# A change to a kernel

A Trainium2 kernel in raw Bass. Each change is traced through the code before it is run; then its result is given, and at the end why.

## The inputs

From the reference program:

~~~python
D_MODEL = 2048
BATCH = 1
SEQ = 256
DEPTH = 1
LRU_WIDTH = D_MODEL // 2
LRU_BLOCKS = 8
LRU_BLOCK = LRU_WIDTH // LRU_BLOCKS
CONV_WIDTH = 4
LRU_C = 8.0
ATTN_HEAD_DIM = 64
ATTN_Q_HEADS = (D_MODEL - LRU_WIDTH) // ATTN_HEAD_DIM
ATTN_KV_HEADS = 2
ATTN_GROUP = ATTN_Q_HEADS // ATTN_KV_HEADS
WINDOW = 128
ATTN_BLOCK = 128
ROPE_THETA = 500000.0
ROPE_DIM = ATTN_HEAD_DIM // 4
Q_WIDTH = ATTN_Q_HEADS * ATTN_HEAD_DIM
KV_WIDTH = ATTN_KV_HEADS * ATTN_HEAD_DIM
MIX_IN = 2 * LRU_WIDTH + Q_WIDTH + 2 * KV_WIDTH
MIX_WIDTH = LRU_WIDTH + Q_WIDTH
PEER_HEADS = 8
PEER_N_KEYS = 128
PEER_N_EXPERTS = PEER_N_KEYS * PEER_N_KEYS
PEER_QUERY_DIM = 256
PEER_HALF = PEER_QUERY_DIM // 2
PEER_TOPK = 16
PEER_TOKEN_CHUNK = 128
NORM_EPS = 1e-6
kernel_name = 'hymba_rglru_swa_sink_peer_adaln'
~~~

The reference program's inputs, by name, type and shape:

~~~text
x: float32 [1, 256, 2048]
c: float32 [1, 2048]
positions: int32 [1, 256]
w_ada: float32 [1, 2048, 12288]
b_ada: float32 [1, 12288]
norm1_g: float32 [1, 2048]
w_in: float32 [1, 2048, 3328]
conv_w: float32 [1, 4, 1024]
conv_b: float32 [1, 1024]
lru_gate_a_w: float32 [1, 8, 128, 128]
lru_gate_a_b: float32 [1, 1024]
lru_gate_x_w: float32 [1, 8, 128, 128]
lru_gate_x_b: float32 [1, 1024]
lru_lambda: float32 [1, 1024]
q_norm_g: float32 [1, 64]
k_norm_g: float32 [1, 64]
attn_sinks: float32 [1, 16]
out_norm_lru_g: float32 [1, 1024]
out_norm_attn_g: float32 [1, 1024]
w_out: float32 [1, 2048, 2048]
norm2_g: float32 [1, 2048]
peer_w_q: float32 [1, 2048, 2048]
peer_sub_keys: float32 [1, 8, 2, 128, 128]
peer_u: float32 [1, 16384, 2048]
peer_v: float32 [1, 16384, 2048]
~~~

## The kernel

This version passes the check below. Parts that the changes do not touch are left out, as marked.

~~~python
import itertools
import math
from contextlib import ExitStack
import numpy as np
import concourse.bass as bass
from concourse import mybir
P = 128
D = 2048
TOK = 256
KC = D // P
TT = TOK // P
LRU = 1024
LC = LRU // P
HD = 64
NQ, NKV = 16, 2
NQK = NQ + NKV
QKV = (NQ + 2 * NKV) * HD
ROT = 8
ROPE_THETA = 500000.0
PH = 8
NKEY = 128
TOPK = 16
EPS = 1e-6
ADA_GROUPS = 6
SH1, SC1, G1, SC2, SH2, G2 = range(ADA_GROUPS)
ADA_PARTS = (0, 1, 2, 4, 3, 5)
NEG = -1e30
GONE = -3e38
RECTS = [(0, 1, 16), (1, 1, 8), (2, 2, 5), (4, 4, 3), (8, 8, 1)]
NCAND = sum(r * c for _, r, c in RECTS)
WSLOTS = 4
ASLOTS = 4
ROWS = 8
PAIR_ROWS = 2 * TT * 2 * TOPK
COLS = {}
# ... lines 36 to 40 left out
NCOLS = _at
NROWV = 2 * HD + NQ
ALU = mybir.AluOpType
ACT = mybir.ActivationFunctionType
AX = mybir.AxisListType.X
# ... lines 46 to 48 left out
class Chain:
    def __init__(self, engine, sem):
        self.engine, self.sem, self.count = engine, sem, 0
    def mark(self, ins):
        ins.then_inc(self.sem, 1)
        self.count += 1
    def settle(self):
        if self.count:
            self.engine.wait_ge(self.sem, self.count)
    def restart(self):
        self.settle()
        self.engine.sem_clear(self.sem)
        self.count = 0
def pairs_before(u):
    return sum(len(unit_heads(w)[1]) // 2 for w in range(u))
def unit_heads(u):
    t, first, n = (0, 8 * u, 8) if u < 2 else (1, 4 * (u - 2), 4)
    heads = list(range(first, first + n, 2)) + list(range(first + 1, first + n, 2))
    return t, heads, P * (t + 1)
MIX_ORDER = list(range(LC, 2 * LC)) + list(range(LC))
UNITS = 6
FIRST_UNIT_CHUNK = 2
def build(nc, xT, cols, rowv, pos, w_ada, w_qkv, w_chunks, gates, keys, peer_u, peer_v, out):
    with ExitStack() as ctx:
        def sb(name, shape, dt=F32):
            return ctx.enter_context(nc.sbuf_tensor(name, shape, dt))
        def sem(name):
            return ctx.enter_context(nc.semaphore(name))
# ... lines 77 to 85 left out
        picks = sb("picks", [P, D])
# ... lines 87 to 97 left out
        def part(n):
            cut[0] += n
            assert cut[0] <= 6 * D
            return mixer[:, cut[0] - n:cut[0]]
# ... lines 102 to 116 left out
        def ring_row(slot):
            if slot < 6:
                return mixer[:, slot * D:(slot + 1) * D]
            return ada_ring[:, ASLOTS - 2 + slot - 6, :]
# ... lines 121 to 123 left out
        rinv = sb("rinv", [P, TOK])
# ... lines 125 to 130 left out
        def little(n, dt=F32):
            at[0] += n
            assert at[0] <= 560
            v = small[:, at[0] - n:at[0]]
            return v if dt == F32 else v.bitcast(dt)
# ... lines 136 to 149 left out
        qk_ms = little(NQK)
# ... lines 151 to 153 left out
        iota_c = little(NCAND)
        idx = [little(TT * TOPK, U32) for _ in range(2)]
        gsm = [little(TT * TOPK) for _ in range(2)]
# ... lines 157 to 160 left out
        tksum = little(TT)
        query_shift = little(2)
        tk = [0]
        def topk_part(n, dt=F32):
            tk[0] += n
            assert tk[0] <= D
            v = picks[:, tk[0] - n:tk[0]]
            return v if dt == F32 else v.bitcast(dt)
        sc_s = topk_part(2 * TT * NKEY)
        top_v = topk_part(2 * TT * TOPK).rearrange("p (a t k) -> p a t k", a=2, t=TT)
        top_i = topk_part(2 * TT * TOPK, U32).rearrange("p (a t k) -> p a t k", a=2, t=TT)
        top_f = topk_part(2 * TT * TOPK).rearrange("p (a t k) -> p a t k", a=2, t=TT)
        cand_s = topk_part(TT * NCAND).rearrange("p (t c) -> p t c", t=TT)
        cand_i = topk_part(TT * NCAND).rearrange("p (t c) -> p t c", t=TT)
        best_v = topk_part(TT * TOPK).rearrange("p (t k) -> p t k", t=TT)
        best_p = topk_part(TT * TOPK, U32).rearrange("p (t k) -> p t k", t=TT)
        best_e = topk_part(TT * TOPK).rearrange("p (t k) -> p t k", t=TT)
        best_f = topk_part(TT * TOPK).rearrange("p (t k) -> p t k", t=TT)
        hot = topk_part(TOPK * NCAND).rearrange("p (k c) -> p k c", k=TOPK)
        gate2 = picks[:, :]
        bank = [ctx.enter_context(nc.psum_tensor(f"bank{i}", [P, 512], F32)) for i in range(8)]
        X_BANK, Y_BANK, GATE_BANK, EVEN_BANK, ODD_BANK, PT_BANK, ADA_BANK, STAT_BANK = range(8)
# ... lines 183 to 193 left out
        s_dve, s_act = sem("s_dve"), sem("s_act")
# ... lines 195 to 206 left out
        s_qkms, s_qkroot, s_qk = sem("s_qkms"), sem("s_qkroot"), sem("s_qk")
# ... lines 208 to 218 left out
        s_qev, s_sps = sem("s_qev"), sem("s_sps")
        s_h2ps, s_h2tok = sem("s_h2ps"), sem("s_h2tok")
        s_bests, s_bexp, s_idx = sem("s_bests"), sem("s_bexp"), sem("s_idx")
# ... lines 222 to 225 left out
        s_g2ps, s_g2 = sem("s_g2ps"), sem("s_g2")
        s_x2ps, s_fin, s_out = sem("s_x2ps"), sem("s_fin"), sem("s_out")
        def col(name, k=None):
            a, b = COLS[name]
            return colv[:, a:b] if k is None else colv[:, a + k:a + k + 1]
        q_gain, k_gain, sink = rows[:, 0:HD], rows[:, HD:2 * HD], rows[:, 2 * HD:2 * HD + NQ]
        def spread(ap, n, axis):
            wide = ap.unsqueeze(axis)
            shape = list(wide.shape)
            shape[axis] = n
            return wide.broadcast_to(shape)
        def piece(stack, n):
            return stack[bass.ds(n, 1)].rearrange("a p n -> (a p) n")
        block = ctx.enter_context(nc.Block())
        @block.sync
        def _(sp):
# ... lines 242 to 269 left out
            for j in range(WSLOTS):
                sp.wait_ge(s_w_used, 3 * KC + j - WSLOTS + 1)
                sp.dma_start(w_ring[:, j, :], w_chunks[2 * KC + j]).then_inc(s_w[j], 16)
                if j == 1:
                    sp.dma_start(keysT[:, :, :], keys.rearrange("p (c n) -> p c n", c=2 * PH)).then_inc(s_keys, 16)
            for j in range(2):
                sp.wait_ge(s_ada_used, ADA_GROUPS * KC - ASLOTS + j + 1)
                sp.dma_start(ada_ring[:, j, :], w_chunks[2 * KC + WSLOTS + j]).then_inc(s_wx[j], 16)
            for j in range(KC - WSLOTS - 2):
                sp.wait_ge(s_w_used, 3 * KC + (j if j < WSLOTS else j + 2) + 1)
                sp.dma_start(w_ring[:, j % WSLOTS, :], w_chunks[2 * KC + WSLOTS + 2 + j]
                             ).then_inc(s_w[j % WSLOTS], 16)
# ... lines 282 to 288 left out
        def _(pool):
# ... lines 290 to 344 left out
            for k in range(KC):
                g.tensor_tensor(hT[:, k, :], hT[:, k, :], rinv[:, :], ALU.mult).then_inc(s_scaled, 1)
            with pool.Fori(0, PH // 2) as i:
                for local in range(PAIR_ROWS):
# ... lines 349 to 352 left out
                    if k == 0:
                        pool.wait_ge(s_idx, i * 2 * TT + parity * TT + t + 1)
                    pool.wait_ge(s_row_used, i * PAIR_ROWS + local + 1)
                    pool.wait_ge(s_hold, i * PAIR_ROWS + local + 1)
# ... lines 357 to 362 left out
        def _(pe):
            mm = nc.tensor.matmul
            def token_sums(dst, parts):
                for k, sq in enumerate(parts):
                    last = mm(dst[:, 0:TOK], ones[:, :], sq, start=(k == 0), stop=(k == len(parts) - 1))
                last.then_inc(s_stat, 1)
            def rows_of(columns_, banks, done):
                for k in range(KC):
                    last = mm(banks[k // 4][:, k % 4 * P:(k % 4 + 1) * P], columns_[:, k:k + 1].broadcast_to([P, P]),
                              ident[:, :], start=True, stop=True)
                    if k % 4 == 3:
                        last.then_inc(done, 1)
            def weight_chunk(dst, weights, src, ready=None, order=range(KC), between=None):
                tokens = src.shape[-1]
                for n, k in enumerate(order):
                    if between is not None and n == between[0]:
                        between[1]()
                    if ready is not None:
                        pe.wait_ge(ready[0], ready[1] + n + 1)
                    last = mm(dst[:, 0:tokens], weights[:, k * P:(k + 1) * P], src[:, k, :],
                              start=(n == 0), stop=(n == KC - 1))
                last.then_inc(s_w_used, 1)
# ... lines 385 to 412 left out
            def scores(u):
                t, heads, keys_n = unit_heads(u)
                pe.wait_ge(s_qkT, 5)
                if u:
                    pe.wait_ge(s_scS, 2 * u)
                for i, h in enumerate(heads):
                    o, at_ = h % 2, i % (len(heads) // 2) * keys_n
                    last = mm(bank[(EVEN_BANK, ODD_BANK)[o]][:, at_:at_ + keys_n],
                              qTr[o * HD:(o + 1) * HD, t, h // 2, :],
                              kTr[o * HD:(o + 1) * HD, h // (NQ // NKV), 0:keys_n], start=True, stop=True)
                last.then_inc(s_scps, 1)
# ... lines 424 to 449 left out
            def gates_of(c):
                if c == 0:
                    pe.wait_ge(s_gatew, 16)
                pe.wait_ge(s_conv, c + 1)
                if c:
                    pe.wait_ge(s_gev, 2 * c)
                for gate in range(2):
                    last = mm(bank[GATE_BANK][:, gate * TOK:(gate + 1) * TOK], gate_w[:, gate, c, :],
                              xconv[c % 2], start=True, stop=True)
                last.then_inc(s_gps, 1)
# ... lines 460 to 497 left out
            token_sums(bank[PT_BANK], [lru_sum[:, :], last_sq[:, TOK:2 * TOK]])
            with pe.Fori(0, KC // WSLOTS) as i:
                for j in range(WSLOTS):
                    pe.wait_ge(s_w[j], i * 16 + 16 * (2 * KC // WSLOTS + 1))
                    pe.wait_ge(s_x2, i * WSLOTS + j + 1)
                    weight_chunk(bank[j], w_ring[:, j, :], mixedT, (s_mix, 0) if j == 0 else None, MIX_ORDER)
            def peer_scores(head, turn, slot):
                for half in range(2):
                    if slot is None:
                        pe.wait_ge(s_wx[half], 16)
                        weights = ada_ring[:, half, :]
                    else:
                        pe.wait_ge(s_w[slot + half], turn * 16 + 16 * (3 * KC // WSLOTS + 1))
                        weights = w_ring[:, slot + half, :]
                    pe.wait_ge(s_qev, head * 2 + half - 1)
                    weight_chunk(bank[half], weights, hT)
                pe.wait_ge(s_bests, head)
                for half in range(2):
                    pe.wait_ge(s_qev, head * 2 + half + 1)
                    last = scores_half(half, keysT[:, bass.ds(head * 2 + half, 1), :].rearrange("p a n -> p (a n)"))
                last.then_inc(s_sps, 1)
            def scores_half(half, kt):
                for t in range(TT):
                    at_ = (half * TT + t) * P
                    last = mm(bank[2][:, at_:at_ + P], qpT[half][:, t * P:(t + 1) * P], kt, start=True, stop=True)
                return last
            pe.wait_ge(s_w[0], 16 * (3 * KC // WSLOTS + 1))
            pe.wait_ge(s_shift2, 1)
            weight_chunk(bank[0], w_ring[:, 0, :], h_wide, (s_amp, 1))
            pe.wait_ge(s_x2add, WSLOTS + KC)
            token_sums(bank[STAT_BANK], [sqsum[:, :]])
            pe.wait_ge(s_w[1], 16 * (3 * KC // WSLOTS + 1))
            weight_chunk(bank[1], w_ring[:, 1, :], h_wide)
            pe.wait_ge(s_keys, 16)
            for half in range(2):
                pe.wait_ge(s_qev, half + 1)
                last = scores_half(half, keysT[:, half, :])
            last.then_inc(s_sps, 1)
            for n in range(TT * 4):
                t, quarter = divmod(n, 4)
                dst = bank[(3, 4, 5, 7)[n % 4]]
                if n >= 4:
                    pe.wait_ge(s_h2tok, n - 3)
                if t == 0:
                    pe.wait_ge(s_h2, 4 * n + 4)
                for k in range(4):
                    last = nc.tensor.transpose(dst[:, k * P:(k + 1) * P],
                                               hT[:, quarter * 4 + k, t * P:(t + 1) * P], ident[:, :])
                last.then_inc(s_h2ps, 1)
            pe.wait_ge(s_h2tok, TT * 4)
            peer_scores(1, 0, 2)
            peer_scores(2, 0, None)
            with pe.Fori(1, 3) as i:
                for parity in range(2):
                    peer_scores(i * 2 + 1 + parity, i, 2 * parity)
            peer_scores(PH - 1, 3, 0)
            pe.wait_ge(s_bests, PH)
            for t in range(TT):
                if t:
                    pe.wait_ge(s_adacol, 4)
                    rows_of(ada_col[:, G2, :], bank[3:7], s_g2ps)
                    pe.wait_ge(s_g2, 4)
                for n in range(4):
                    dst = bank[((0, 1, 2, 7), (3, 4, 5, 6))[t][n]]
                    for k in range(4):
                        last = nc.tensor.transpose(dst[:, k * P:(k + 1) * P],
                                                   x2T[:, n * 4 + k, t * P:(t + 1) * P], ident[:, :])
                    last.then_inc(s_x2ps, 1)
        @block.scalar
        def _(act):
            fn = nc.scalar.activation
            own = Chain(act, s_act)
            act.wait_ge(s_cols, 16)
            fn(amp, col("c"), ACT.Tanh, scale=0.5).then_inc(s_silu, 1)
            own.mark(fn(lam_t[0], col("lam"), ACT.Abs))
            own.settle()
            fn(lam_t[0], lam_t[0], ACT.Exp, scale=-1.0).then_inc(s_lamexp, 1)
            act.wait_ge(s_xin, 16)
            for q in range(4):
# ... lines 577 to 581 left out
            def root(v):
                roots[0] += 1
                act.wait_ge(s_mean, roots[0])
                fn(v, v, ACT.Sqrt).then_inc(s_root, 1)
            root(rinv[:, :])
            for k in range(KC):
                act.wait_ge(s_scaled, k + 1)
                act.wait_ge(s_shift1, k + 1)
                act.wait_ge(s_scale1, k + 1)
                fn(hT[:, k, :], hT[:, k, :], ACT.Identity, bias=ada_col[:, SH1, k:k + 1], scale=amp[:, k:k + 1]
                   ).then_inc(s_h, 1)
            act.wait_ge(s_w_used, KC)
            for t in range(TT):
                for b, dst in ((2 * t, qS[:, t, 0:512]), (2 * t + 1, qS[:, t, 512:1024]), (4 + t, kvS[:, t, :])):
                    fn(dst, bank[b][:, 0:dst.shape[-1]], ACT.Copy).then_inc(s_qkvS, 1)
            def qk_transpose():
                act.wait_ge(s_qkTps, 1)
                for n, b in enumerate((EVEN_BANK, ODD_BANK, PT_BANK, STAT_BANK)):
                    fn(qTr[:, n // 2, n % 2 * 4:n % 2 * 4 + 4, :], bank[b][:, :].rearrange("p (h n) -> p h n", h=4),
                       ACT.Copy).then_inc(s_qkT, 1)
                fn(kTr, bank[ADA_BANK][:, :].rearrange("p (k n) -> p k n", k=NKV), ACT.Copy).then_inc(s_qkT, 1)
            def scores(u):
                _, heads, keys_n = unit_heads(u)
                act.wait_ge(s_shift, u + 1)
                v = probs[u % 2][:, 0:len(heads) * (keys_n + 1)].rearrange("p (h k) -> p h k", h=len(heads))
                for h in range(len(heads)):
                    fn(v[:, h, :], v[:, h, :], ACT.Exp, bias=mx[:, h:h + 1], accum_out=den[:, h:h + 1]
                       ).then_inc(s_exp, 1)
            def probs_out(u):
                for b in range(2):
                    act.wait_ge(s_PTps, 2 * u + b + 1)
                    if u >= 2 and b == 0:
                        act.wait_ge(s_pvps, u - 1)
                    fn(probsT[u % 2][:, b * 512:(b + 1) * 512], bank[(PT_BANK, STAT_BANK)[b]][:, :],
                       ACT.Copy).then_inc(s_PT, 1)
            def values_out(u):
                t, heads, _ = unit_heads(u)
                act.wait_ge(s_pvps, u + 1)
                pairs, first = len(heads) // 2, heads[0] // 2
                fn(mixedT[:, LC + first:LC + first + pairs, t * P:(t + 1) * P],
                   bank[ADA_BANK][:, 0:pairs * P].rearrange("p (h n) -> p h n", h=pairs),
                   ACT.Copy).then_inc(s_pv, 1)
            def gates_of(c):
                b = c % 2
                if c == 0:
                    act.wait_ge(s_lam, 1)
                if c >= 2:
                    act.wait_ge(s_lru, c - 1)
                act.wait_ge(s_gps, c + 1)
                fn(th_r[b], bank[GATE_BANK][:, 0:TOK], ACT.Tanh, bias=half_ab[:, c:c + 1], scale=0.5
                   ).then_inc(s_gev, 1)
                fn(th_i[b], bank[GATE_BANK][:, TOK:2 * TOK], ACT.Tanh, bias=half_xb[:, c:c + 1], scale=0.5
                   ).then_inc(s_gev, 1)
                act.wait_ge(s_gev, 2 * c + 1)
                fn(decay[b], th_r[b], ACT.Exp, bias=c4[:, c:c + 1], scale=c4[:, c:c + 1]).then_inc(s_decay, 1)
                fn(drive[b], th_r[b], ACT.Tanh, bias=c4[:, c:c + 1], scale=c4[:, c:c + 1]).then_inc(s_decay, 1)
            def input_scale(c):
                act.wait_ge(s_mag, c + 1)
                fn(drive[c % 2], drive[c % 2], ACT.Sqrt, scale=-1.0).then_inc(s_sqrt, 1)
            for c in range(LC):
                b = c % 2
                u = c - FIRST_UNIT_CHUNK
                if c < TT:
                    act.wait_ge(s_qkms, c + 1)
                    fn(qk_ms, qk_ms, ACT.Sqrt).then_inc(s_qkroot, 1)
                if u >= 0:
                    scores(u)
                act.wait_ge(s_w_used, KC + 2 * c + 1)
                if c >= 2:
                    act.wait_ge(s_conv, c - 1)
                elif c == 0:
                    act.wait_ge(s_const, 8)
                fn(xpad[b][:, 3:3 + TOK], bank[X_BANK][:, 0:TOK], ACT.Copy).then_inc(s_xev, 1)
                if c >= 2:
                    act.wait_ge(s_gps, c - 1)
                act.wait_ge(s_xev, c + 1)
                fn(xconv[b], xpad[b][:, 0:TOK], ACT.Identity, bias=col("conv_b", c), scale=col("conv_w", c)
                   ).then_inc(s_tap, 1)
                if c:
                    gates_of(c - 1)
                if u >= 0:
                    probs_out(u)
                if c:
                    input_scale(c - 1)
                if c == LC - 1:
                    gates_of(c)
                act.wait_ge(s_w_used, KC + 2 * c + 2)
                if c >= 2:
# ... lines 670 to 682 left out
            root(rinv[:, :])
            with act.Fori(0, KC // WSLOTS) as i:
                for j in range(WSLOTS):
                    act.wait_ge(s_x2, i * WSLOTS + j + WSLOTS + 1)
                    act.wait_ge(s_x2add, i * WSLOTS + j + 1)
                    fn(x2_squares[:, j * TOK:(j + 1) * TOK].unsqueeze(1), x2T[:, bass.ds(i * WSLOTS + j, 1), :], ACT.Square
                       ).then_inc(s_x2sq, 1)
            root(rinv[:, :])
            act.wait_ge(s_adacol, 3)
            for k in range(KC):
                act.wait_ge(s_scaled, KC + k + 1)
                fn(hT[:, k, :], hT[:, k, :], ACT.Identity, bias=ada_col[:, SH2, k:k + 1]).then_inc(s_h2, 1)
            def queries(head):
                for half in range(2):
                    act.wait_ge(s_w_used, head * 2 + half + 3 * KC + 1)
                    if half == 0:
                        act.wait_ge(s_sps, head)
                    fn(qpT[half][:, :], bank[half][:, 0:TOK], ACT.Copy).then_inc(s_qev, 1)
            def best_exp(head):
                act.wait_ge(s_bests, head + 1)
                fn(best_e, best_e, ACT.Exp).then_inc(s_bexp, 1)
            def expert_gelu(head, t):
                act.wait_ge(s_row_used, head * (2 * TT * TOPK) + t * 2 * TOPK + TOPK + ROWS)
                fn(gel, dots, ACT.Gelu_apprx_tanh).then_inc(s_gelu, 1)
            for n in range(TT * 4):
                t, quarter = divmod(n, 4)
                act.wait_ge(s_h2ps, n + 1)
                fn(h2tok[:, t, quarter * 512:(quarter + 1) * 512], bank[(3, 4, 5, 7)[n % 4]][:, :], ACT.Copy
                   ).then_inc(s_h2tok, 1)
            best_exp(0)
            def head_step(head, more):
                if more:
                    queries(head + 1)
                else:
                    for n in range(4):
                        act.wait_ge(s_g2ps, n + 1)
                        fn(gate2[:, n * 512:(n + 1) * 512], bank[3 + n][:, :], ACT.Copy).then_inc(s_g2, 1)
                expert_gelu(head, 0)
                if more:
                    best_exp(head + 1)
                expert_gelu(head, 1)
            with act.Fori(0, PH - 1) as head:
                head_step(head, True)
            head_step(PH - 1, False)
        @block.vector
        def _(dve):
            v = nc.vector
            own = Chain(dve, s_dve)
            def link(ins):
                own.mark(ins)
                own.settle()
            dve.sem_inc(s_x2, WSLOTS)
            dve.sem_inc(s_row_used, ROWS)
            v.memset(ones[:, :], 1.0).then_inc(s_ones, 1)
            for b in range(2):
                own.mark(v.memset(xpad[b][:, 0:3], 0.0))
            for j in range(ROT):
                own.mark(v.memset(invf[:, j:j + 1], float(np.float32(ROPE_THETA ** (-j / ROT)))))
            dve.wait_ge(s_cols, 16)
            dve.wait_ge(s_silu, 1)
            link(v.scalar_tensor_tensor(silu_c, amp, 1.0, col("c"), ALU.add, ALU.mult))
            v.tensor_scalar(silu_c, silu_c, 0.5, None, ALU.mult).then_inc(s_silu, 1)
            gained_bias = ada_col[:, SC1, :]
            link(v.scalar_tensor_tensor(gained_bias, col("b_ada")[:, SC1 * KC:(SC1 + 1) * KC], 1.0, col("norm1_g"),
                                        ALU.add, ALU.mult))
            for n in range(4):
                dve.wait_ge(s_rowps, n + 1)
                v.tensor_copy(silu_row[:, n * 512:(n + 1) * 512], bank[n][:, :]).then_inc(s_row_ready, 1)
            def ada_product(slot, dst):
                v.tensor_tensor_reduce(ada_ring[:, slot, :], ada_ring[:, slot, :], silu_row[:, :], 1.0, 0.0,
                                       ALU.mult, ALU.add, dst).then_inc(s_ada_used, 1)
            def ada_piece(n):
                g, k = divmod(n, KC)
                dve.wait_ge(s_ada[n % ASLOTS], 16 * (n // ASLOTS + 1))
                ada_product(n % ASLOTS, ada_col[:, g, k:k + 1])
                if k == KC - 1:
                    dve.wait_ge(s_ada_used, n + 1)
                    v.tensor_tensor(ada_col[:, g, :], ada_col[:, g, :], col("b_ada")[:, g * KC:(g + 1) * KC], ALU.add
                                    ).then_inc(s_adacol, 1)
                    dve.wait_ge(s_adacol, g - G1 + 1)
            means = [0]
            def mean(dst, src, n):
                means[0] += 1
                dve.wait_ge(s_stat, means[0])
                v.tensor_scalar(dst, src[:, 0:TOK], 1.0 / n, EPS, ALU.mult, ALU.add).then_inc(s_mean, 1)
            def invert(dst, n):
                dve.wait_ge(s_root, n)
                v.reciprocal(dst, dst).then_inc(s_inv, 1)
                dve.wait_ge(s_inv, n)
            def gain_and_scale(gain, g):
                v.scalar_tensor_tensor(amp, ada_col[:, g, :], 1.0, col(gain), ALU.add, ALU.mult).then_inc(s_amp, 1)
            dve.wait_ge(s_row_ready, 4)
            dve.wait_ge(s_pos, 16)
# ... lines 776 to 791 left out
            link(v.tensor_scalar(zz, z, 2.0, None, ALU.add))
            link(v.reciprocal(zz, zz))
            link(v.tensor_tensor(z, z, zz, ALU.mult))
            link(v.tensor_tensor(zz, z, z, ALU.mult))
            link(v.tensor_scalar(s, zz, 1.0 / 17, None, ALU.mult))
            for odd in (15, 13, 11, 9, 7, 5, 3):
                link(v.scalar_tensor_tensor(s, s, 1.0 / odd, zz, ALU.add, ALU.mult))
            link(v.scalar_tensor_tensor(s, s, 1.0, z, ALU.add, ALU.mult))
            link(v.tensor_scalar(b1, col("lam"), -1.0, 0.0, ALU.mult, ALU.max))
            link(v.scalar_tensor_tensor(s, s, 2.0, b1, ALU.mult, ALU.add))
            own.mark(v.tensor_scalar(half_ab, col("gate_a_b"), 0.5, None, ALU.mult))
            own.mark(v.tensor_scalar(half_xb, col("gate_x_b"), 0.5, None, ALU.mult))
            own.settle()
            v.tensor_scalar(c4, s, -4.0, None, ALU.mult).then_inc(s_lam, 1)
            dve.wait_ge(s_sin, 2)
            link(v.tensor_tensor(cos_t, cos_t, cos_t, ALU.mult))
            link(v.tensor_scalar(cos_t, cos_t, -2.0, 1.0, ALU.mult, ALU.add))
            mean(rinv[:, :], bank[STAT_BANK], D)
            invert(rinv[:, :], 1)
            with dve.Fori(0, KC // 2) as i:
                for j in range(0, ASLOTS, 2):
                    for n in (j, j + 1):
                        dve.wait_ge(s_ada[n], i * 16 + 16)
                        ada_product(n, ada_dot[:, n:n + 1])
                    dve.wait_ge(s_ada_used, i * ASLOTS + j + 2)
                    k = bass.ds(i * 2 + j // 2, 1)
                    v.tensor_scalar(ada_col[:, SH1, k], ada_dot[:, j:j + 1],
                                    col("b_ada")[:, bass.ds(i * 2 + j // 2 + SH1 * KC, 1)], None, ALU.add
                                    ).then_inc(s_shift1, 1)
                    v.tensor_scalar(amp[:, k], ada_dot[:, j + 1:j + 2], col("norm1_g")[:, k], gained_bias[:, k],
                                    ALU.mult, ALU.add).then_inc(s_scale1, 1)
            def qk_norm(t):
                dve.wait_ge(s_qkvS, 3 * (t + 1))
                dve.wait_ge(s_rows, 16)
                q = qS[:, t, :].rearrange("p (h d) -> p h d", h=NQ)
                k = kvS[:, t, 0:P].rearrange("p (h d) -> p h d", h=NKV)
                sq = qk_square.rearrange("p (h d) -> p h d", h=NQK)
                own.mark(v.tensor_tensor(sq[:, 0:NQ, :], q, q, ALU.mult))
                own.mark(v.tensor_tensor(sq[:, NQ:NQK, :], k, k, ALU.mult))
                own.settle()
                link(v.tensor_reduce(qk_ms, sq, AX, ALU.add))
                v.tensor_scalar(qk_ms, qk_ms, 1.0 / HD, EPS, ALU.mult, ALU.add).then_inc(s_qkms, 1)
                dve.wait_ge(s_qkroot, t + 1)
                link(v.reciprocal(qk_ms, qk_ms))
                sides = ((q, NQ, qk_ms[:, 0:NQ], q_gain), (k, NKV, qk_ms[:, NQ:NQK], k_gain))
                for x, n, r, _ in sides:
                    own.mark(v.tensor_tensor(x, x, spread(r, HD, 2), ALU.mult))
                own.settle()
                for x, n, _, gain in sides:
                    own.mark(v.tensor_tensor(x, x, spread(gain, n, 1), ALU.mult))
                own.settle()
                sin, cos = sin_t[:, t * ROT:(t + 1) * ROT], cos_t[:, t * ROT:(t + 1) * ROT]
                places = []
                for x, n, base in ((q, NQ, 0), (k, NKV, 4 * NQ * ROT)):
                    tmp = qk_square[:, base:base + 4 * n * ROT].rearrange("p (a h d) -> p a h d", a=4, h=n)
                    places.append((x, tmp))
                    for a, (half, w) in enumerate(((0, cos), (1, sin), (1, cos), (0, sin))):
                        own.mark(v.tensor_tensor(tmp[:, a], x[:, :, half * ROT:(half + 1) * ROT],
                                                 spread(w, n, 1), ALU.mult))
                own.settle()
                for x, tmp in places:
                    own.mark(v.tensor_tensor(x[:, :, 0:ROT], tmp[:, 0], tmp[:, 1], ALU.subtract))
                    own.mark(v.tensor_tensor(x[:, :, ROT:2 * ROT], tmp[:, 2], tmp[:, 3], ALU.add))
                own.settle()
                for u in range(2):
                    last = v.tensor_copy(kdup[:, t, :, u, :], k)
                    if u == 0:
                        own.mark(last)
                own.settle()
                last.then_inc(s_qk, 1)
            def softmax(u):
                t, heads, keys_n = unit_heads(u)
                n = len(heads)
                pr = probs[u % 2][:, 0:n * (keys_n + 1)].rearrange("p (h k) -> p h k", h=n)
                if u >= 2:
                    dve.wait_ge(s_PTps, 2 * (u - 1))
                for o in range(2):
                    own.mark(v.tensor_copy(pr[:, o * n // 2:(o + 1) * n // 2, keys_n:keys_n + 1],
                                           sink[:, heads[0] + o:heads[0] + n:2].unsqueeze(2)))
                dve.wait_ge(s_scps, u + 1)
                for o, b in enumerate((EVEN_BANK, ODD_BANK)):
                    v.scalar_tensor_tensor(pr[:, o * n // 2:(o + 1) * n // 2, 0:keys_n],
                                           bank[b][:, :].rearrange("p (h k) -> p h k", h=n // 2), HD ** -0.5,
                                           spread(mask[t], n // 2, 1), ALU.mult, ALU.add).then_inc(s_scS, 1)
                own.settle()
                dve.wait_ge(s_scS, 2 * u + 2)
                link(v.tensor_reduce(mx[:, 0:n], pr, AX, ALU.max))
                v.tensor_scalar(mx[:, 0:n], mx[:, 0:n], -1.0, None, ALU.mult).then_inc(s_shift, 1)
                mid_piece()
                dve.wait_ge(s_exp, 2 * pairs_before(u + 1))
                link(v.reciprocal(den[:, 0:n], den[:, 0:n]))
                v.tensor_tensor(pr[:, :, 0:keys_n], pr[:, :, 0:keys_n], spread(den[:, 0:n], keys_n, 2),
                                ALU.mult).then_inc(s_prob, 1)
            pieces = iter(range(2 * KC, ADA_GROUPS * KC))
            def mid_piece():
                for n in itertools.islice(pieces, 1):
                    ada_piece(n)
            def convolve(c):
                b = c % 2
                dve.wait_ge(s_tap, c + 1)
                taps = [colv[:, COLS["conv_w"][0] + k * LC + c:COLS["conv_w"][0] + k * LC + c + 1] for k in range(4)]
                for k in range(1, 4):
                    ins = v.scalar_tensor_tensor(xconv[b], xpad[b][:, k:k + TOK], taps[k], xconv[b],
                                                 ALU.mult, ALU.add)
                    if k < 3:
                        link(ins)
                ins.then_inc(s_conv, 1)
            def magnitude(c):
                b = c % 2
                dve.wait_ge(s_decay, 2 * c + 2)
                link(v.tensor_tensor(bscan, decay[b], decay[b], ALU.mult))
                v.scalar_tensor_tensor(drive[b], bscan, 1.0, drive[b], ALU.add, ALU.mult).then_inc(s_mag, 1)
                dve.wait_ge(s_mag, c + 1)
                link(v.scalar_tensor_tensor(bscan, th_i[b], 1.0, xconv[b], ALU.add, ALU.mult))
            def recurrence(c):
                b = c % 2
                dve.wait_ge(s_sqrt, c + 1)
                link(v.scalar_tensor_tensor(bscan, bscan, 0.5, drive[b], ALU.mult, ALU.mult))
                link(v.tensor_tensor_scan(mixedT[:, c, :], decay[b], bscan, 0.0, ALU.mult, ALU.add))
                dve.wait_ge(s_yev, c + 1)
                v.tensor_tensor(mixedT[:, c, :], mixedT[:, c, :], ysil[b], ALU.mult).then_inc(s_lru, 1)
            for c in range(LC):
                u = c - FIRST_UNIT_CHUNK
                if c < TT:
                    qk_norm(c)
                    mid_piece()
                if u >= 0:
                    softmax(u)
                convolve(c)
                mid_piece()
                if c:
                    magnitude(c - 1)
                mid_piece()
                if c:
                    recurrence(c - 1)
                mid_piece()
            magnitude(LC - 1)
            mean(sqsum[:, :], bank[STAT_BANK], LRU)
            recurrence(LC - 1)
            invert(sqsum[:, :], 2)
            for k in MIX_ORDER:
                if k == 0:
                    mean(rinv[:, :], bank[PT_BANK], LRU)
                    invert(rinv[:, :], 3)
                v.scalar_tensor_tensor(mixedT[:, k, :], mixedT[:, k, :], col("out_g", k),
                                       (rinv if k < LC else sqsum)[:, :], ALU.mult, ALU.mult).then_inc(s_mix, 1)
            gain_and_scale("norm2_g", SC2)
            dve.wait_ge(s_amp, 1)
            for c in range(KC):
# ... lines 941 to 945 left out
                dve.wait_ge(s_x2, WSLOTS + c + 1)
                v.tensor_scalar(hT[:, c, :], x2T[:, c, :], amp[:, c:c + 1], None, ALU.mult).then_inc(s_amp, 1)
                mid_piece()
                mid_piece()
            mean(rinv[:, :], bank[STAT_BANK], D)
            invert(rinv[:, :], 4)
            for half in range(2):
# ... lines 953 to 955 left out
                v.tensor_scalar(qpT[half][:, :], qpT[half][:, :], query_shift[:, half:half + 1], None, ALU.add
                                ).then_inc(s_qev, 1)
            def top16(values_, src, at_):
                for j in range(len(src)):
                    own.mark(v.max(values_[j][:, 0:8], src[j]))
                own.settle()
                for j in range(len(src)):
                    own.mark(v.max_index(at_[j][:, 0:8], values_[j][:, 0:8], src[j]))
                own.settle()
                for j in range(len(src)):
                    own.mark(v.match_replace(src[j], values_[j][:, 0:8], src[j], GONE))
                own.settle()
                for j in range(len(src)):
                    own.mark(v.max(values_[j][:, 8:16], src[j]))
                own.settle()
                for j in range(len(src)):
                    own.mark(v.max_index(at_[j][:, 8:16], values_[j][:, 8:16], src[j]))
                own.settle()
            def select(head, parity):
                dve.wait_ge(s_sps, head + 1)
                link(v.tensor_copy(sc_s, bank[2][:, :]))
                for t in range(TT):
                    top16([top_v[:, a, t, :] for a in range(2)],
                          [sc_s[:, (a * TT + t) * NKEY:(a * TT + t + 1) * NKEY] for a in range(2)],
                          [top_i[:, a, t, :] for a in range(2)])
                    own.mark(v.tensor_scalar(top_f[:, 0, t], top_i[:, 0, t], float(NKEY), None, ALU.mult))
                    own.mark(v.tensor_copy(top_f[:, 1, t], top_i[:, 1, t]))
                    for dst, src in ((cand_s, top_v), (cand_i, top_f)):
                        off = 0
                        for i0, r, n in RECTS:
                            own.mark(v.tensor_tensor(
                                dst[:, t, off:off + r * n].rearrange("p (r n) -> p r n", r=r),
                                spread(src[:, 0, t, i0:i0 + r], n, 2), spread(src[:, 1, t, 0:n], r, 1), ALU.add))
                            off += r * n
                        own.settle()
                    top16([best_v[:, t, :]], [cand_s[:, t, :]], [best_p[:, t, :]])
                    shifted = v.tensor_tensor(best_e[:, t, :], best_v[:, t, :],
                                              best_v[:, t, 0:1].broadcast_to([P, TOPK]), ALU.subtract)
                    if t == TT - 1:
                        shifted.then_inc(s_bests, 1)
                    else:
                        own.mark(shifted)
                    link(v.tensor_copy(best_f[:, t, :], best_p[:, t, :]))
                    link(v.tensor_tensor(hot, spread(best_f[:, t, :], NCAND, 2), spread(iota_c, TOPK, 1),
                                         ALU.is_equal))
                    link(v.tensor_tensor(hot, hot, spread(cand_i[:, t, :], TOPK, 1), ALU.mult))
                    if t == TT - 1:
                        dve.wait_ge(s_bests, head + 1)
                    link(v.tensor_reduce(best_v[:, t, :], hot, AX, ALU.add))
                    v.tensor_copy(idx[parity][:, t * TOPK:(t + 1) * TOPK], best_v[:, t, :]).then_inc(s_idx, 1)
                dve.wait_ge(s_bexp, head + 1)
                link(v.tensor_reduce(tksum, best_e, AX, ALU.add))
                link(v.reciprocal(tksum, tksum))
                link(v.tensor_tensor(gsm[parity].rearrange("p (t k) -> p t k", t=TT), best_e,
                                     spread(tksum, TOPK, 2), ALU.mult))
            def experts(i, parity, t):
                base = (parity * TT + t) * 2 * TOPK
                for k in range(TOPK):
                    local = base + k
                    dve.wait_ge(s_row[local % ROWS], i * (16 * PAIR_ROWS // ROWS) + 16 * (local // ROWS + 1))
                    v.tensor_tensor_reduce(ring_row(local % ROWS), ring_row(local % ROWS), h2tok[:, t, :], 1.0, 0.0,
                                           ALU.mult, ALU.add, dots[:, k:k + 1]).then_inc(s_row_used, 1)
                dve.wait_ge(s_gelu, i * 2 * TT + parity * TT + t + 1)
                link(v.tensor_tensor(wgt, gel, gsm[parity][:, t * TOPK:(t + 1) * TOPK], ALU.mult))
                for k in range(TOPK):
                    local = base + TOPK + k
                    dve.wait_ge(s_row[local % ROWS], i * (16 * PAIR_ROWS // ROWS) + 16 * (local // ROWS + 1))
                    dve.wait_ge(s_row_used, i * PAIR_ROWS + local + ROWS)
                    v.scalar_tensor_tensor(peer[:, t, :], ring_row(local % ROWS), wgt[:, k:k + 1], peer[:, t, :],
                                           ALU.mult, ALU.add).then_inc(s_row_used, 1)
            def head_pair(i, more):
                experts(i, 0, 0)
                select(i * 2 + 1, 1)
                experts(i, 0, 1)
                experts(i, 1, 0)
                if more:
                    select(i * 2 + 2, 0)
                else:
                    finish(0)
                experts(i, 1, 1)
            def finish(t):
                dve.wait_ge(s_g2, 4)
                dve.wait_ge(s_row_used, ROWS + PH * TT * 2 * TOPK - (TT - 1 - t) * 2 * TOPK)
                for n in range(4):
                    cols_ = slice(n * 512, (n + 1) * 512)
                    link(v.tensor_tensor(peer[:, t, cols_], peer[:, t, cols_], gate2[:, cols_], ALU.mult))
                    dve.wait_ge(s_x2ps, 4 * t + n + 1)
                    v.tensor_tensor(peer[:, t, cols_], peer[:, t, cols_],
                                    bank[((0, 1, 2, 7), (3, 4, 5, 6))[t][n]][:, :], ALU.add).then_inc(s_fin, 1)
            dve.wait_ge(s_const, 9)
            select(0, 0)
            dve.wait_ge(s_h2tok, TT * 4)
            own.restart()
            with dve.Fori(0, PH // 2 - 1) as i:
                head_pair(i, True)
                own.restart()
            head_pair(PH // 2 - 1, False)
            finish(1)
def kernel(**inputs):
    import concourse.bacc as bacc
    from concourse.bass_utils import run_bass_kernel_spmd
    a = {n: np.asarray(x) for n, x in inputs.items()}
    def columns(v):
        return v.reshape(-1, P).T
    w_in = a["w_in"][0]
    halves = w_in[:, 0:2 * LRU].reshape(KC, P, 2, LC, P)
    ada = a["w_ada"][0].T.reshape(ADA_GROUPS, KC, P, D)
    def chunks(w):
        return w.reshape(KC, P, -1, P).transpose(2, 1, 0, 3).reshape(-1, P, D)
# ... lines 1065 to 1085 left out
    for name, x in arrays.items():
        x = np.ascontiguousarray(x)
        sent[f"in_{name}"] = x
        args.append(nc.dram_tensor(f"in_{name}", x.shape, mybir.dt.from_np(x.dtype), kind="ExternalInput").ap())
    result = nc.dram_tensor("result", (TOK, D), F32, kind="ExternalOutput").ap()
# ... lines 1091 to 1094 left out
~~~

## The check

Each version is built for the chip and then run in the instruction-level simulator with its race detector on. The run must end, and the outputs must be finite and agree with the reference within bounds. A version can fail by a data race, a semaphore race, a deadlock, NaN or inf, wrong values, a read of memory that it has not written, or a refusal by the build. The simulator fills memory that was never written with NaN and refuses most reads of bytes that still belong to an earlier tile.

## Change 1, to the kernel above

~~~diff
--- before.py
+++ after.py
@@ -511,7 +511,7 @@
                         weights = w_ring[:, slot + half, :]
                     pe.wait_ge(s_qev, head * 2 + half - 1)
                     weight_chunk(bank[half], weights, hT)
-                pe.wait_ge(s_bests, head)
+                pe.wait_ge(s_bests, head * TT)
                 for half in range(2):
                     pe.wait_ge(s_qev, head * 2 + half + 1)
                     last = scores_half(half, keysT[:, bass.ds(head * 2 + half, 1), :].rearrange("p a n -> p (a n)"))
@@ -551,7 +551,7 @@
                 for parity in range(2):
                     peer_scores(i * 2 + 1 + parity, i, 2 * parity)
             peer_scores(PH - 1, 3, 0)
-            pe.wait_ge(s_bests, PH)
+            pe.wait_ge(s_bests, PH * TT)
             for t in range(TT):
                 if t:
                     pe.wait_ge(s_adacol, 4)
@@ -600,6 +600,9 @@
                     fn(qTr[:, n // 2, n % 2 * 4:n % 2 * 4 + 4, :], bank[b][:, :].rearrange("p (h n) -> p h n", h=4),
                        ACT.Copy).then_inc(s_qkT, 1)
                 fn(kTr, bank[ADA_BANK][:, :].rearrange("p (k n) -> p k n", k=NKV), ACT.Copy).then_inc(s_qkT, 1)
+            def qk_root(t):
+                act.wait_ge(s_qkms, t + 1)
+                fn(qk_ms, qk_ms, ACT.Sqrt).then_inc(s_qkroot, 1)
             def scores(u):
                 _, heads, keys_n = unit_heads(u)
                 act.wait_ge(s_shift, u + 1)
@@ -641,9 +644,8 @@
             for c in range(LC):
                 b = c % 2
                 u = c - FIRST_UNIT_CHUNK
-                if c < TT:
-                    act.wait_ge(s_qkms, c + 1)
-                    fn(qk_ms, qk_ms, ACT.Sqrt).then_inc(s_qkroot, 1)
+                if c == 0:
+                    qk_root(0)
                 if u >= 0:
                     scores(u)
                 act.wait_ge(s_w_used, KC + 2 * c + 1)
@@ -657,6 +659,8 @@
                 act.wait_ge(s_xev, c + 1)
                 fn(xconv[b], xpad[b][:, 0:TOK], ACT.Identity, bias=col("conv_b", c), scale=col("conv_w", c)
                    ).then_inc(s_tap, 1)
+                if c == 0:
+                    qk_root(1)
                 if c:
                     gates_of(c - 1)
                 if u >= 0:
@@ -698,9 +702,9 @@
                     if half == 0:
                         act.wait_ge(s_sps, head)
                     fn(qpT[half][:, :], bank[half][:, 0:TOK], ACT.Copy).then_inc(s_qev, 1)
-            def best_exp(head):
-                act.wait_ge(s_bests, head + 1)
-                fn(best_e, best_e, ACT.Exp).then_inc(s_bexp, 1)
+            def best_exp(head, t):
+                act.wait_ge(s_bests, head * TT + t + 1)
+                fn(best_e[:, t, :], best_e[:, t, :], ACT.Exp, accum_out=tksum[:, t:t + 1]).then_inc(s_bexp, 1)
             def expert_gelu(head, t):
                 act.wait_ge(s_row_used, head * (2 * TT * TOPK) + t * 2 * TOPK + TOPK + ROWS)
                 fn(gel, dots, ACT.Gelu_apprx_tanh).then_inc(s_gelu, 1)
@@ -709,18 +713,19 @@
                 act.wait_ge(s_h2ps, n + 1)
                 fn(h2tok[:, t, quarter * 512:(quarter + 1) * 512], bank[(3, 4, 5, 7)[n % 4]][:, :], ACT.Copy
                    ).then_inc(s_h2tok, 1)
-            best_exp(0)
+            for t in range(TT):
+                best_exp(0, t)
             def head_step(head, more):
                 if more:
                     queries(head + 1)
-                else:
-                    for n in range(4):
-                        act.wait_ge(s_g2ps, n + 1)
-                        fn(gate2[:, n * 512:(n + 1) * 512], bank[3 + n][:, :], ACT.Copy).then_inc(s_g2, 1)
-                expert_gelu(head, 0)
-                if more:
-                    best_exp(head + 1)
-                expert_gelu(head, 1)
+                for t in range(TT):
+                    expert_gelu(head, t)
+                    if more:
+                        best_exp(head + 1, t)
+                    elif t == 0:
+                        for n in range(4):
+                            act.wait_ge(s_g2ps, n + 1)
+                            fn(gate2[:, n * 512:(n + 1) * 512], bank[3 + n][:, :], ACT.Copy).then_inc(s_g2, 1)
             with act.Fori(0, PH - 1) as head:
                 head_step(head, True)
             head_step(PH - 1, False)
@@ -806,20 +811,25 @@
             dve.wait_ge(s_sin, 2)
             link(v.tensor_tensor(cos_t, cos_t, cos_t, ALU.mult))
             link(v.tensor_scalar(cos_t, cos_t, -2.0, 1.0, ALU.mult, ALU.add))
-            mean(rinv[:, :], bank[STAT_BANK], D)
-            invert(rinv[:, :], 1)
-            with dve.Fori(0, KC // 2) as i:
+            def part_at(k):
+                return slice(k, k + 1) if isinstance(k, int) else bass.ds(k, 1)
+            def shift1_scale1(i):
                 for j in range(0, ASLOTS, 2):
                     for n in (j, j + 1):
                         dve.wait_ge(s_ada[n], i * 16 + 16)
                         ada_product(n, ada_dot[:, n:n + 1])
                     dve.wait_ge(s_ada_used, i * ASLOTS + j + 2)
-                    k = bass.ds(i * 2 + j // 2, 1)
+                    k = part_at(i * 2 + j // 2)
                     v.tensor_scalar(ada_col[:, SH1, k], ada_dot[:, j:j + 1],
-                                    col("b_ada")[:, bass.ds(i * 2 + j // 2 + SH1 * KC, 1)], None, ALU.add
+                                    col("b_ada")[:, part_at(i * 2 + j // 2 + SH1 * KC)], None, ALU.add
                                     ).then_inc(s_shift1, 1)
                     v.tensor_scalar(amp[:, k], ada_dot[:, j + 1:j + 2], col("norm1_g")[:, k], gained_bias[:, k],
                                     ALU.mult, ALU.add).then_inc(s_scale1, 1)
+            shift1_scale1(0)
+            mean(rinv[:, :], bank[STAT_BANK], D)
+            invert(rinv[:, :], 1)
+            with dve.Fori(1, KC // 2) as i:
+                shift1_scale1(i)
             def qk_norm(t):
                 dve.wait_ge(s_qkvS, 3 * (t + 1))
                 dve.wait_ge(s_rows, 16)
@@ -912,12 +922,15 @@
                 v.tensor_tensor(mixedT[:, c, :], mixedT[:, c, :], ysil[b], ALU.mult).then_inc(s_lru, 1)
             for c in range(LC):
                 u = c - FIRST_UNIT_CHUNK
-                if c < TT:
-                    qk_norm(c)
-                    mid_piece()
+                if c == 0:
+                    qk_norm(0)
                 if u >= 0:
                     softmax(u)
                 convolve(c)
+                if c == 0:
+                    qk_norm(1)
+                if c < TT:
+                    mid_piece()
                 mid_piece()
                 if c:
                     magnitude(c - 1)
@@ -971,43 +984,37 @@
                 for j in range(len(src)):
                     own.mark(v.max_index(at_[j][:, 8:16], values_[j][:, 8:16], src[j]))
                 own.settle()
-            def select(head, parity):
-                dve.wait_ge(s_sps, head + 1)
-                link(v.tensor_copy(sc_s, bank[2][:, :]))
-                for t in range(TT):
-                    top16([top_v[:, a, t, :] for a in range(2)],
-                          [sc_s[:, (a * TT + t) * NKEY:(a * TT + t + 1) * NKEY] for a in range(2)],
-                          [top_i[:, a, t, :] for a in range(2)])
-                    own.mark(v.tensor_scalar(top_f[:, 0, t], top_i[:, 0, t], float(NKEY), None, ALU.mult))
-                    own.mark(v.tensor_copy(top_f[:, 1, t], top_i[:, 1, t]))
+            def select(head, parity, t):
+                if t == 0:
+                    dve.wait_ge(s_sps, head + 1)
+                    link(v.tensor_copy(sc_s, bank[2][:, :]))
+                top16([top_v[:, a, t, :] for a in range(2)],
+                      [sc_s[:, (a * TT + t) * NKEY:(a * TT + t + 1) * NKEY] for a in range(2)],
+                      [top_i[:, a, t, :] for a in range(2)])
+                own.mark(v.tensor_scalar(top_f[:, 0, t], top_i[:, 0, t], float(NKEY), None, ALU.mult))
+                own.mark(v.tensor_copy(top_f[:, 1, t], top_i[:, 1, t]))
+                own.settle()
+                off = 0
+                for i0, r, n in RECTS:
                     for dst, src in ((cand_s, top_v), (cand_i, top_f)):
-                        off = 0
-                        for i0, r, n in RECTS:
-                            own.mark(v.tensor_tensor(
-                                dst[:, t, off:off + r * n].rearrange("p (r n) -> p r n", r=r),
-                                spread(src[:, 0, t, i0:i0 + r], n, 2), spread(src[:, 1, t, 0:n], r, 1), ALU.add))
-                            off += r * n
-                        own.settle()
-                    top16([best_v[:, t, :]], [cand_s[:, t, :]], [best_p[:, t, :]])
-                    shifted = v.tensor_tensor(best_e[:, t, :], best_v[:, t, :],
-                                              best_v[:, t, 0:1].broadcast_to([P, TOPK]), ALU.subtract)
-                    if t == TT - 1:
-                        shifted.then_inc(s_bests, 1)
-                    else:
-                        own.mark(shifted)
-                    link(v.tensor_copy(best_f[:, t, :], best_p[:, t, :]))
-                    link(v.tensor_tensor(hot, spread(best_f[:, t, :], NCAND, 2), spread(iota_c, TOPK, 1),
-                                         ALU.is_equal))
-                    link(v.tensor_tensor(hot, hot, spread(cand_i[:, t, :], TOPK, 1), ALU.mult))
-                    if t == TT - 1:
-                        dve.wait_ge(s_bests, head + 1)
-                    link(v.tensor_reduce(best_v[:, t, :], hot, AX, ALU.add))
-                    v.tensor_copy(idx[parity][:, t * TOPK:(t + 1) * TOPK], best_v[:, t, :]).then_inc(s_idx, 1)
-                dve.wait_ge(s_bexp, head + 1)
-                link(v.tensor_reduce(tksum, best_e, AX, ALU.add))
-                link(v.reciprocal(tksum, tksum))
-                link(v.tensor_tensor(gsm[parity].rearrange("p (t k) -> p t k", t=TT), best_e,
-                                     spread(tksum, TOPK, 2), ALU.mult))
+                        own.mark(v.tensor_tensor(
+                            dst[:, t, off:off + r * n].rearrange("p (r n) -> p r n", r=r),
+                            spread(src[:, 0, t, i0:i0 + r], n, 2), spread(src[:, 1, t, 0:n], r, 1), ALU.add))
+                    off += r * n
+                own.settle()
+                top16([best_v[:, t, :]], [cand_s[:, t, :]], [best_p[:, t, :]])
+                v.tensor_tensor(best_e[:, t, :], best_v[:, t, :], best_v[:, t, 0:1].broadcast_to([P, TOPK]),
+                                ALU.subtract).then_inc(s_bests, 1)
+                link(v.tensor_copy(best_f[:, t, :], best_p[:, t, :]))
+                link(v.tensor_tensor(hot, spread(best_f[:, t, :], NCAND, 2), spread(iota_c, TOPK, 1), ALU.is_equal))
+                link(v.tensor_tensor(hot, hot, spread(cand_i[:, t, :], TOPK, 1), ALU.mult))
+                dve.wait_ge(s_bests, head * TT + t + 1)
+                link(v.tensor_reduce(best_v[:, t, :], hot, AX, ALU.add))
+                v.tensor_copy(idx[parity][:, t * TOPK:(t + 1) * TOPK], best_v[:, t, :]).then_inc(s_idx, 1)
+                dve.wait_ge(s_bexp, head * TT + t + 1)
+                link(v.reciprocal(tksum[:, t:t + 1], tksum[:, t:t + 1]))
+                link(v.tensor_scalar(gsm[parity][:, t * TOPK:(t + 1) * TOPK], best_e[:, t, :], tksum[:, t:t + 1],
+                                     None, ALU.mult))
             def experts(i, parity, t):
                 base = (parity * TT + t) * 2 * TOPK
                 for k in range(TOPK):
@@ -1025,14 +1032,17 @@
                                            ALU.mult, ALU.add).then_inc(s_row_used, 1)
             def head_pair(i, more):
                 experts(i, 0, 0)
-                select(i * 2 + 1, 1)
+                select(i * 2 + 1, 1, 0)
                 experts(i, 0, 1)
+                select(i * 2 + 1, 1, 1)
                 experts(i, 1, 0)
                 if more:
-                    select(i * 2 + 2, 0)
+                    select(i * 2 + 2, 0, 0)
                 else:
                     finish(0)
                 experts(i, 1, 1)
+                if more:
+                    select(i * 2 + 2, 0, 1)
             def finish(t):
                 dve.wait_ge(s_g2, 4)
                 dve.wait_ge(s_row_used, ROWS + PH * TT * 2 * TOPK - (TT - 1 - t) * 2 * TOPK)
@@ -1043,7 +1053,8 @@
                     v.tensor_tensor(peer[:, t, cols_], peer[:, t, cols_],
                                     bank[((0, 1, 2, 7), (3, 4, 5, 6))[t][n]][:, :], ALU.add).then_inc(s_fin, 1)
             dve.wait_ge(s_const, 9)
-            select(0, 0)
+            for t in range(TT):
+                select(0, 0, t)
             dve.wait_ge(s_h2tok, TT * 4)
             own.restart()
             with dve.Fori(0, PH // 2 - 1) as i:
~~~

### Trace

1. The hunks in order.
 - PE: the waits on `s_bests` become `head * TT` and `PH * TT` (TT = 2).
 - ACT: `qk_root(t)` holds the wait on `s_qkms` and the Sqrt of `qk_ms`. Root 0 stays at the start of c = 0, and root 1 moves from c = 1 to after the tap of c = 0.
 - ACT: `best_exp(head, t)` works on `best_e[:, t, :]` and also writes `tksum[:, t:t+1]`. The order in `head_step` changes, and the `gate2` copies move behind `expert_gelu(7, 0)`.
 - DVE: `shift1_scale1(0)` runs before `mean`/`invert` 1, and the loop is `Fori(1, 8)`.
 - DVE: `qk_norm(1)` moves to after `convolve(0)`.
 - DVE: `select` is split by t. `s_bests` and `s_bexp` count 2 per head, and `head_pair` interleaves the halves.

2. `s_bests`. Each `select(head, parity, t)` increments it once, so head h, token tile t brings it to 2h + t + 1. The DVE order is (0,0), (0,1); trip i gives (2i+1,0), (2i+1,1), (2i+2,0), (2i+2,1); the last trip, i = 3, gives (7,0), (7,1). The final value is 16 = `PH * TT`. `peer_scores(1)` waits for 2, head 2 for 4, head 7 for 14. May PE overwrite bank 2 too early? Bank 2 is read only by the copy to `sc_s` at t = 0, which `link` settles before either increment, so the wait covers it with room.

3. Does `sc_s` survive between t = 0 and t = 1, with experts between them? `experts` writes ring rows, `dots`, `wgt` and `peer`. `sc_s` is columns 0:512 of `picks`, and outside `select` the only printed writer of those columns is `gate2`, at the end. The t = 1 columns 128:256 and 384:512 stay untouched by t = 0, which names columns 0:128 and 256:384.

4. ACT against DVE, at head 0. ACT: `queries(1)`, gelu(0,0), exp(1,0), gelu(0,1), exp(1,1). DVE: experts(0,0,0), select(1,·,0), experts(0,0,1), select(1,·,1). These match. Head 1: `queries(2)`, gelu(1,0), exp(2,0), gelu(1,1), exp(2,1), against experts(0,1,0), select(2,0), experts(0,1,1), select(2,1). These match too. Head 6 in trip 3 has the shape of head 0. Head 7: gelu(7,0), gate copies, gelu(7,1), against experts(3,1,0), finish(0), experts(3,1,1).

5. Is there a cycle through PE? `queries(3)` needs head 3's weight chunks, behind `peer_scores(2)`, whose `s_bests >= 4` is given by select(1,·,1). That comes before experts(0,1,0). select(2,0,0) needs `s_sps >= 3`, which needs `s_qev` 5 and 6 from `queries(2)`, issued at the start of ACT's head 1. All of these precede the consumer, so no cycle forms.

6. The start. select(0,0,0) now waits `s_bexp >= 1` before t = 1. ACT reaches exp(0,0) after eight `h2tok` copies. Those need `s_h2ps` 8 from PE, whose transposes follow the first `s_sps` and wait only on `s_h2` and `s_h2tok`, both ACT's. Nothing there waits on DVE's second half.

7. Pool and `idx`. Pool's wait `i*4 + parity*2 + t + 1` matches the increments (2i+parity, t). experts(i,0,1) needs 4i+2, given by select(2i,0,1) at the end of the trip before; experts(i,1,1) needs 4i+4, given before experts(i,1,0). For reuse: `idx[0]` t = 0 is rewritten after experts(i,0,0) has waited for all its rows, and t = 1 only after experts(i,1,1). `idx[1]` is rewritten in the next trip, after its experts. `gsm` has the same life. `s_hold` is incremented in lines left out and is untouched by the diff.

8. `tksum` and `best_e`. DVE increments `s_bests` on the subtraction, ACT waits for it, exponentiates in place and sums; DVE waits `s_bexp >= 2h+t+1`. The reciprocal is linked before `tksum` serves as a pointer scalar, which matters because the Trainium skill's Vector engine page says that consecutive DVE instructions do not make a statistic safe for the next one. The `tensor_scalar` is linked too, so next head's ACT write cannot meet a read. Does the accumulator start afresh? `den` in the unchanged softmax is filled by the same `accum_out` form and never cleared, over six units. The operand is fp32 [P, 1] in SBUF.

9. Inside `select`. `top_f` is settled before both candidate sums. `off` grows once per rectangle after both destinations: 0, 16, 24, 34, 46, ending at 54. `best_v` is overwritten only after `s_bests >= head*TT+t+1`, which closes the subtraction's read. The `idx` copy's read of `best_v` is followed by linked work on the same in-order engine before any rewrite.

10. `gate2` covers all of `picks`. Can ACT write it while select(7,1,1) still reads? PE's `s_bests >= 16` is met in the middle of that select, so `s_g2ps` alone would not protect `hot`. ACT first passes gelu(7,0), waiting `s_row_used >= 7*64 + 16 + 8 = 472`. That is met by the sixteenth dot of experts(3,1,0): 8 + 3*128 + 64 + 16 = 472. DVE issues those after select(7,1,1), whose last instruction is linked. The moved copies are therefore exactly behind the last reader. finish(0) waits `s_g2` 4; ACT needs only PE's rows, and PE needs only `s_bests` 16 and `s_adacol` 4.

11. `own.restart()`. select(2i+2,0,1) now ends the body; every `own` increment is settled before the clear, and only DVE waits on that semaphore. Each trip has the same count.

12. `qk_norm(1)`. ACT c = 0: root 0, X copy, tap 0, root 1. DVE: norm 0, `convolve(0)` on `s_tap` 1, norm 1 up to `s_qkms` 2, then `s_qkroot` 2. The orders match. `qk_ms` is rewritten after norm 0 has settled. Its inputs need `s_qkvS` 6, all given before the loop. Does `convolve(0)` share bytes with the `qk_square` scratch? The declaration is left out, but `xconv[0]` already had to live across norm 1, since `magnitude(0)` reads it afterwards. Mid pieces at c = 0 remain four, and at c = 1 also four.

13. `s_qk` reaches 2 sooner. PE's transposes are left out in part. The banks read for q, k and v are freed by `s_qkvS` 6, which norm 1 waits for, and PE's own order is unchanged. Nothing printed depends on the lost delay.

14. `shift1_scale1(0)`. Waits are `s_ada[0..3] >= 16` and `s_ada_used >= 2, 4`; the loop from 1 waits 32 and 6, 8. `part_at(0)` yields `slice(0, 1)`, and a register expression yields `bass.ds`. `silu_row` is ready (`s_row_ready` 4), `gained_bias` was linked, and `amp`'s tanh was read by a linked instruction. Could the first four ring loads wait for `invert` 1? SP's lines 242 to 269 are left out; the loads fill free slots, and no printed line makes them depend on `s_inv`. The earlier `s_ada_used` increments only release consumed slots.

15. Weighing. No certain fault is found. The riskiest new access is ACT's write of `gate2` over `picks` beside select(7,1,1), closed by `act.wait_ge(s_row_used, ...)` in `expert_gelu(7, 0)`. Remaining doubt lies in the unseen SP order before the first ada pieces and in unseen aliases around `qk_norm(1)`. The forecast is that the version should pass.

Verdict before the run: it passes the check (chance of passing: 85 in 100).

### Result

The version passed the check.

## Why change 1 passed

A near version failed with a data race:

~~~text
RaceCondition: Single-core race (core 0)
WRITE(picks) without proper synchronization with prior op READ(picks) which is DVE instruction #1758, but this WRITE is only synchronized with DVE instructions through #1753.
Prior Instruction I-5324 : DVE TensorCopy wait:S[s_dve]>=67 out=[dt.uint32@small_set+400:[[560, 128], [1, 16]]] in=[dt.float32@picks_set+936:[[2048, 128], [1, 16]]]  update:S[s_idx]++1
Current Instruction I-3406 : ACT Activation wait:S[s_g2ps]>=2 out=[dt.float32@picks_set+512:[[2048, 128], [1, 512]]] in=[dt.float32@bank4_set:[[512, 128], [1, 512]], 0, 1, 0] func=ActivationFunctionType.Copy  update:S[s_g2]++1
~~~

From that version to this one:

~~~diff
--- before.py
+++ after.py
@@ -719,12 +719,12 @@
                 if more:
                     queries(head + 1)
-                else:
-                    for n in range(4):
-                        act.wait_ge(s_g2ps, n + 1)
-                        fn(gate2[:, n * 512:(n + 1) * 512], bank[3 + n][:, :], ACT.Copy).then_inc(s_g2, 1)
                 for t in range(TT):
                     expert_gelu(head, t)
                     if more:
                         best_exp(head + 1, t)
+                    elif t == 0:
+                        for n in range(4):
+                            act.wait_ge(s_g2ps, n + 1)
+                            fn(gate2[:, n * 512:(n + 1) * 512], bank[3 + n][:, :], ACT.Copy).then_inc(s_g2, 1)
             with act.Fori(0, PH - 1) as head:
                 head_step(head, True)
~~~

The weakest place is the `gate2` copy, since `gate2 = picks[:, :]` covers the whole top-k scratch. PE's `pe.wait_ge(s_bests, PH * TT)` opens too early: the sixteenth increment sits on the subtraction into `best_e`, and the same `select` still uses `hot` and `best_v` afterwards. What holds is the wait in `expert_gelu(7, 0)`: 7*64 + 0 + 16 + 8 = 472, reached by the sixteenth dot of `experts(3, 1, 0)` (8 + 3*128 + 64 + 16). DVE issues that dot after all of `select(7, 1, 1)`.

In the near version the copies stood before `expert_gelu(head, 0)`. The last such wait was then `expert_gelu(6, 1)`, 6*64 + 32 + 16 + 8 = 440, met in `experts(3, 0, 1)`, which now comes before `select(7, 1, 1)`. The message names I-5324, the copy into `idx`, reading `picks` at 936: `best_v` starts at 920, so this is its t = 1 part. I-3406 writes `picks` from 512, the copy n = 1. In the kernel before the change, the same 440 sufficed, because the whole `select(7, 1)` came before `experts(3, 0, 1)`. The deciding rule, every reader finished before the overwrite, comes from the message and the code.

The trace in hindsight. The forecast was right. Step 10 decided it: it saw that `s_bests` 16 is met in the middle of `select(7, 1, 1)` and closed the risk with 472, and the near version's message confirms that risk. The recounts agree: `s_bests` ends at 16, `off` at 54, the `s_idx` thresholds are 4i+2 and 4i+4, and the first `s_ada_used` waits are 2 and 4.

Steps 13 and 14 rested in part on left-out lines, the PE transposes and SP's ring loads, and step 12 on the unseen declaration of `qk_square`. Step 8 inferred a fresh accumulator from the `den` use. The pass settles these doubts for the simulator only; behaviour on a chip was not run.

To carry over. When a stage is split and its second half moves past other work, recompute for each later overwrite of its scratch which wait now covers the last reader. A semaphore raised in the middle of the stage does not cover the reads after it.
